# A change to a kernel

A Trainium2 kernel in raw Bass. Each change is traced through the code before it is run; then its result is given, and at the end why.

## The inputs

From the reference program:

~~~python
D_MODEL = 2048
BATCH = 1
SEQ = 256
DEPTH = 2
GRID_W = 64
CTX_LEN = 256
D_MIX = D_MODEL
SGU_WIDTH = D_MIX // 2
SGU_GROUPS = 8
SGU_GROUP_DIM = SGU_WIDTH // SGU_GROUPS
CHUNK = 128
ATTN_WIDTH = D_MIX - SGU_WIDTH
HEAD_DIM = 128
N_Q_HEADS = ATTN_WIDTH // HEAD_DIM
N_KV_HEADS = 2
KV_WIDTH = N_KV_HEADS * HEAD_DIM
Q_BLOCK = 128
ROPE_THETA = 10000.0
EPS = 1e-6
SPLIT_POINTS = (
    SGU_WIDTH,
    2 * SGU_WIDTH,
    3 * SGU_WIDTH,
    3 * SGU_WIDTH + ATTN_WIDTH,
    3 * SGU_WIDTH + ATTN_WIDTH + KV_WIDTH,
    3 * SGU_WIDTH + ATTN_WIDTH + 2 * KV_WIDTH,
)
KV_START = SPLIT_POINTS[3]
KV_END = SPLIT_POINTS[5]
D_IN = SPLIT_POINTS[5] + ATTN_WIDTH
CHUNK_2 = 64
N_EVEN = (DEPTH + 1) // 2
N_ODD = DEPTH // 2
ROPE_THETA_2 = 500000.0
NORM_EPS = 1e-5
A_HEADS = 8
A_HEAD_DIM = 128
A_ROPE_DIM = A_HEAD_DIM // 4
A_NOPE_DIM = A_HEAD_DIM - A_ROPE_DIM
A_V_DIM = 128
A_WIDTH = A_HEADS * A_V_DIM
A_Q_RANK = 512
A_KV_RANK = 256
IDX_HEADS = 16
IDX_DIM = 64
def setup_inputs(seed=0):
    out = dict(first_inputs(seed))
    for name, value in second_inputs(seed + 1).items():
        if name != "x":
            out[name + "_2"] = value
    return out
def setup_inputs(seed=0):
    import zlib
    import numpy as np
    out = dict(_drawn_inputs(seed))
    spreads = {}
    factors = {'ctx': 2.713,
     'norm_w': 3.719,
     'b_mod': 3.207,
     'b_sgu': 5.991,
     'v_norm_w': 7.041,
     'q_norm_w': 8.0,
     'k_norm_w': 8.0,
     'norm_xattn_2': 8.0,
     'norm_mem_2': 8.0,
     'final_norm_2': 23.643,
     'dsa_cq_norm_2': 3.555,
     'dsa_ckv_norm_2': 8.0,
     'dsa_kidx_norm_2': 3.547,
     'rwkv_w2_2': 3.675,
     'rwkv_a0_2': 3.6,
     'rwkv_k_k_2': 117.491,
     'rwkv_k_a_2': 17.704,
     'rwkv_ln_w_2': 25.082,
     'rwkv_ln_b_2': 28.987,
     's5_lam_re_2': 64.0,
     's5_lam_im_2': 22.176,
     's5_log_dt_2': 25.2,
     's5_b_re_2': 30.728,
     's5_b_im_2': 31.28,
     's5_c_re_2': 30.744,
     's5_c_im_2': 31.008,
     's5_b_glu_2': 200.0,
     'norm_ffn_2': 8.0,
     's5_w_glu_2': 38.224,
     'odd_w_in_2': 8.0,
     'odd_w_out_2': 8.0,
     's5_d_2': 8.0}
    for name, (base, spread) in spreads.items():
        noise = np.random.default_rng([zlib.crc32(name.encode()), seed]).standard_normal(out[name].shape)
        drawn = base * np.exp(spread * noise) if base else spread * noise
        out[name] = jnp.asarray(drawn.astype(out[name].dtype))
    for name, factor in factors.items():
        out[name] = (out[name] * factor).astype(out[name].dtype)
    return out
~~~

## The kernel

This version passes the check below. Parts that the changes do not touch are left out, as marked.

~~~python
from contextlib import ExitStack, contextmanager
from collections import defaultdict
import numpy as np
import concourse.bass as bass
from concourse import mybir
from concourse.alu_op_type import AluOpType as ALU
ACT = mybir.ActivationFunctionType
AX = mybir.AxisListType.X
F32 = mybir.dt.float32
F32R = mybir.dt.float32r
I32 = mybir.dt.int32
P = 128
D = 2048
SEQ = 256
TT = SEQ // P
KT = D // P
CH = 512
RING = 8
KS = 2
HD = 128
B1_COLS, B1_HALF = 5632, 1024
EVEN_COLS = 4240
A_COLS = 880
B_W, B_H, B_D = 1024, 16, 64
RC = 32
NRC = SEQ // RC
FFN = 8192
S5_STEP = 64
PAIRS = 64
NEG = -3.0e38
TAKEN = -1.0e38
DECAY = float(np.exp(np.float32(-0.5)))
TWO_PI = 6.283185307179586
def cody_waite():
    c1 = 6.28125
    c2 = float(np.float32(np.round((TWO_PI - c1) * 2**19) / 2**19))
    return c1, c2, float(np.float32(TWO_PI - c1 - c2))
class Eng:
    def __init__(self, e, sem, own):
        self.e, self.sem, self.own = e, sem, own
        self.cnt, self.seen = defaultdict(int), defaultdict(int)
        self.last, self.i, self.slopes = None, None, {}
    def at(self, name, v):
        return v if self.i is None or name not in self.slopes else self.i * self.slopes[name] + v
    def inc(self, ins, name=None):
        name = name or self.own
        ins.then_inc(self.sem(name), 1)
        self.cnt[name] += 1
        self.last = (name, self.cnt[name])
        return ins
    def sync(self):
        self.e.wait_ge(self.sem(self.last[0]), self.at(*self.last))
    def need(self, name, k=1):
        self.seen[name] += k
        self.e.wait_ge(self.sem(name), self.at(name, self.seen[name]))
    def flag(self, name):
        self.sync()
        self.e.nop().then_inc(self.sem(name), 1)
        self.cnt[name] += 1
    @contextmanager
    def loop(self, n, slopes):
        before = {k: self.cnt[k] + self.seen[k] for k in slopes}
# ... lines 63 to 93 left out
    def chunk_slots(self):
        return [min(KS, self.kt - KS * s) for s in range(self.slots)]
class Pair:
    def __init__(self, hi, lo, raw):
        self.hi, self.lo, self.raw = hi, lo, raw
    def at(self, k, n, cols):
        return Pair(*(v[:, k:k + n, cols] for v in (self.hi, self.lo, self.raw)))
    def at_reg(self, k, n, cols):
        return Pair(*(v[:, bass.ds(k, n), cols] for v in (self.hi, self.lo, self.raw)))
    def flat(self):
        return Pair(*(v.rearrange("p k t -> p (k t)") for v in (self.hi, self.lo, self.raw)))
def chunks(first, last):
    return [(c, min(CH, last - c)) for c in range(first, last, CH)]
def two_blocks(nc, I, out, stop=None, dbg=None, dump=()):
    ctx = ExitStack()
    with ctx:
        sems = {}
        def sem(name):
            if name not in sems:
                sems[name] = ctx.enter_context(nc.semaphore(name))
            return sems[name]
        def sb(name, shape, dt=F32):
            return ctx.enter_context(nc.sbuf_tensor(name, shape, dt))
        BIG_W = 30720
        def over_big(name, off, n):
            with ExitStack() as place:
                if off:
                    place.enter_context(nc.sbuf_tensor(name + "_before", [P, off], F32))
                return place.enter_context(nc.sbuf_tensor(name, [P, n], F32R))
# ... lines 123 to 127 left out
        with nc.sbuf_tensor("ring_r", [P, RING, 2, KS, CH], F32R) as ring_r:
# ... lines 129 to 151 left out
        att_s = sb("att_s", [P, 16])
        stage = sb("stage", [P, 2, CH])
        prob = sb("prob", [P, 2, CH])
        prob_t = sb("prob_t", [P, 2, 4, P])
# ... lines 156 to 159 left out
        acc = [ctx.enter_context(nc.psum_tensor(f"acc{i}", [P, CH], F32)) for i in range(4)]
        tp = [ctx.enter_context(nc.psum_tensor(f"tp{i}", [P, CH], F32)) for i in range(4)]
        def dram(name, shape):
            return nc.dram_tensor(name, shape, F32, kind="Internal").ap()
# ... lines 164 to 170 left out
        def shaped(v, *shape):
            if len(shape) == 1:
                return v
            names = "abcd"[:len(shape)]
            return v.rearrange(f"p ({' '.join(names)}) -> p {' '.join(names)}", **dict(zip(names[1:], shape[1:])))
        def view(off, *shape):
            return shaped(big[:, off:off + int(np.prod(shape))], *shape)
        def pair(off, *shape):
            n = int(np.prod(shape))
            hi, lo = pairs[off, n]
            return Pair(shaped(hi[:, :], *shape), shaped(lo[:, :], *shape), view(off + n, *shape))
# ... lines 182 to 201 left out
        HID = [stage, prob]
# ... lines 203 to 209 left out
        CONSTS, ROWS = 15, 2 + len(C1) + len(C2)
        def col(name, n=KT):
            t, at = (cols1, C1[name]) if name in C1 else (cols2, C2[name])
            return t[:, at:at + n]
        def mod_col(layer, cond, part):
            at = ((layer * 2 + cond) * 2 + part) * KT
            return modc[:, at:at + KT]
        W = lambda name, i=None: I[name] if i is None else I[name][i]
        gemms = defaultdict(list)
        MODS = [(l, c) for l in range(2) for c in range(12)]
# ... lines 220 to 263 left out
        ORDER = ["load", "mod", "b1_0", "b1_1", "even", "xat0", "ffn0", "odd", "xat1", "ffn1", "final"]
# ... lines 265 to 272 left out
        def b1_units(layer):
            units, mix = [], mixes[layer]
            for t in ([0, 1, 2, 3] if layer == 0 else [0, 1]):
                keys = [0, 1, 2, 3] if t < 2 else [2, 3]
                for h in range(8):
                    units.append(dict(
                        q=q_t[:, h, t * P:(t + 1) * P], k=k_t[:, h // 4, keys[0] * P:(keys[-1] + 1) * P],
                        v=[kvb[:, j, 256 + (h // 4) * HD:256 + (h // 4 + 1) * HD] for j in keys],
                        out=mix[:, t, B1_HALF + h * HD:B1_HALF + (h + 1) * HD], gated=True, bias=None))
            return units
# ... lines 283 to 288 left out
        def xat_units():
            return [dict(q=xa_qt[:, h, t * P:(t + 1) * P], k=xa_kt[:, h, :],
                         v=[xa_kv[:, j, 512 + h * HD:512 + (h + 1) * HD] for j in range(TT)],
                         out=xa_o[:, t, h * HD:(h + 1) * HD], gated=False, bias=None)
                    for t in range(TT) for h in range(4)]
# ... lines 294 to 316 left out
        def dsa_units():
            return [dict(q=d_qt[:, h, t * P:(t + 1) * P], k=d_kt[:, h, :],
                         v=[d_v[:, j, h * HD:(h + 1) * HD] for j in range(TT)],
                         out=ya[:, t, h * HD:(h + 1) * HD], gated=False, bias=d_bias[:, t, :])
                    for t in range(TT) for h in range(8)]
# ... lines 322 to 348 left out
        s_u = view(16384, TT, D)
        s_C = view(16384, PAIRS, 2, 32)
        s_lam = view(28672, 12, PAIRS)
        s_l2 = view(29440, 2, 2, PAIRS)
        s_car = view(29696, 3, 2, PAIRS)
        s_ld = view(30080, P)
        s_lr = view(30208, 2, P)
        s_br = view(20480, PAIRS, 16)
        s_bi = view(21504, PAIRS, 16)
        s_be = [view(22528 + 2048 * i, PAIRS, 2, 16) for i in range(2)]
        s_cn = [view(26624 + 1024 * i, KT, 64) for i in range(2)]
        s_ce = [view(12288 + 2048 * i, KT, 2, 64) for i in range(2)]
        s_zs = pair(20480, KT, SEQ)
        s_pre = view(12288, KT, SEQ)
        s_sig = view(16384, TT, D)
        block = ctx.enter_context(nc.Block())
        @block.sync
        def _(sp):
            q = 0
            freed, full = 0, 0
            free_at = []
            def load(g, w_cols, s, slot):
                kt = g.chunk_slots()[s]
                src = g.w[s * KS * P:(s * KS + kt) * P, :].rearrange("(q p) n -> p q n", p=P)
                n0, width = w_cols
                sp.dma_start(ring[:, slot, 1, 0:kt, 0:width], src[:, :, bass.ds(n0, width)]) \
                    .then_inc(sem(f"ring_full{slot}"), 16)
            for st in stages:
                for g in gemms[st]:
                    for c in range(g.n):
                        for s in range(g.slots):
                            for j in range(1 + len(g.riders)):
                                if s < g.slots - 1:
                                    freed += 1
                                    free_at.append(("ring_free", freed))
                                else:
                                    free_at.append(("gemm_full", full + (c + 1) * g.tiles + j))
                    full += g.n * g.tiles + len(g.riders)
                    per = g.body * g.slots
                    def plain(c):
                        nonlocal q
                        for s in range(g.slots):
                            for h in [g] + g.riders:
                                if q >= RING:
                                    name, v = free_at[q - RING]
                                    sp.wait_ge(sem(name), v)
                                load(h, (g.cols[c] if h is g else h.cols[0]), s, q % RING)
                                q += 1
                    for c in range(g.lead):
                        plain(c)
                    first = g.lead + (g.body if g.turns else 0)
                    for c in range(g.lead, first):
                        plain(c)
                    if g.turns:
                        with sp.Fori(0, g.turns - 1) as i:
                            for j in range(per):
                                name, v = free_at[q + j - RING]
                                slope = free_at[q + j - RING + per][1] - v if g.turns > 2 else 0
                                sp.wait_ge(sem(name), i * slope + v if slope else v)
                                c, s = first + j // g.slots, j % g.slots
                                load(g, (i * (g.body * CH) + g.cols[c][0], CH), s, (q + j) % RING)
                        q += per * (g.turns - 1)
                    for c in range(g.tail, g.n):
                        plain(c)
            if dbg is not None:
                sp.wait_ge(sem("all_done"), 3)
                for a, b in dump:
                    sp.dma_start(dbg[:, a:b], big[:, a:b]).then_inc(sem("dbg"), 16)
                sp.dma_start(dbg[:, 30000:30128], modc[:, :]).then_inc(sem("dbg"), 16)
                sp.wait_ge(sem("dbg"), 16 * len(dump) + 16)
        @block.gpsimd
        def _(pool):
            L = Eng(pool, sem, "pool_step")
            def dma(dst, src, name):
                with nc.allow_non_contiguous_dma(reason="small constant"):
                    pool.dma_start(dst, src).then_inc(sem(name), 16)
            def row(src, n):
                return src.rearrange("(o n) -> o n", o=1).to_broadcast([P, n])
# ... lines 427 to 519 left out
                def chunk_in(c):
                    for o in range(2):
                        for j, (r, x) in enumerate(((0, 0), (RC, 0), (0, 1))):
                            dma(w_kbv[c % 2][64 * o + r:64 * o + r + RC, x].rearrange("p h d -> p (h d)"),
                                kbv_d[c * RC:(c + 1) * RC, o, j], f"kbv_in{c % 2}")
# ... lines 525 to 570 left out
        def _(pe):
            E = Eng(pe, sem, "pe_step")
# ... lines 573 to 576 left out
            def begin(owner):
                g = len(owners)
                if g >= 4:
                    pe.wait_ge(sem(owners[g - 4][0]), owners[g - 4][1])
                given[owner] += 1
                owners.append((owner, given[owner]))
                return acc[g % 4]
            def mod_product(g, bank, kk, slot, k):
                at = 32 * (kk % 4)
                return pe.matmul(bank[at:at + 32, :], silu_c[:, kk, :], ring[:, slot, 1, k, :], start=(kk < 4), stop=(kk >= g.kt - 4))
            def gemm(g, lhs, hook=None):
# ... lines 588 to 593 left out
                def chunk(c, i, j0, s0):
                    width = g.cols[c][1]
                    for s, kt in enumerate(g.chunk_slots()):
# ... lines 597 to 627 left out
                        for j, r in enumerate(g.riders):
                            u = use + 1 + j
                            pe.wait_ge(sem(f"ring_full{u % RING}"), 16 * (u // RING + 1))
                            if s == 0:
                                r.bank = len(tp_owners) % 4
                                if len(tp_owners) >= 4:
                                    pe.wait_ge(sem(tp_owners[-4][0]), tp_owners[-4][1])
                                tp_owners.append(("act_free", base + g.tiles + j + 1))
                            for k in range(kt):
# ... lines 637 to 642 left out
                if g.turns:
# ... lines 644 to 646 left out
                    if hook:
                        slopes |= {"sq_ready": per_groups, "tp_full": per_groups, "raw_ready": per_groups}
                    with E.loop(g.turns, slopes) as i:
                        for b in range(g.body):
# ... lines 651 to 658 left out
                given["act_free"] += len(g.riders)
            def turn(blocks, freed="tp_free"):
                n = len(tp_owners)
                bank = tp[n % 4]
                if n >= 4:
                    pe.wait_ge(sem(tp_owners[n - 4][0]), tp_owners[n - 4][1])
                tp_given[freed] += 1
                tp_owners.append((freed, tp_given[freed]))
                for j, b in enumerate(blocks):
                    mm = pe.transpose(bank[0:b.shape[-1], j * P:j * P + b.shape[0]], b, ident[0:b.shape[0], 0:b.shape[0]])
                E.inc(mm, "tp_full")
                return tp_owners[-1]
            def turn_all(src, tiles, width, ready=None, freed="raw_ready"):
                if ready:
                    E.need(ready)
                for t in range(tiles):
                    if not ready:
                        E.need("src_ready")
                    for k in range(0, width // P, 4):
                        turn([src(t)[:, (k + j) * P:(k + j + 1) * P] for j in range(min(4, width // P - k))], freed)
            def attend(units):
                n = len(units)
                score_at, turned = {}, {}
                for i in range(n + 2):
                    if i < n:
                        u = units[i]
                        bank = begin("act_free" if u["bias"] is None else "dve_free")
                        score_at[i] = owners[-1]
                        E.inc(pe.matmul(bank[:, 0:u["k"].shape[-1]], u["q"], u["k"], start=True, stop=True), "score_full")
                    if 0 <= i - 1 < n:
                        u = units[i - 1]
                        if u["bias"] is None:
                            pe.wait_ge(sem(score_at[i - 1][0]), score_at[i - 1][1])
                        else:
                            E.need("p_ready")
                        turned[i - 1] = turn([prob[:, (i - 1) % 2, j * P:(j + 1) * P] for j in range(len(u["v"]))])
                    if i >= 2:
                        u = units[i - 2]
                        pe.wait_ge(sem(turned[i - 2][0]), turned[i - 2][1])
                        bank = begin("dve_free")
                        for j, v in enumerate(u["v"]):
                            mm = pe.matmul(bank[:, 0:HD], prob_t[:, (i - 2) % 2, j, :], v,
                                           start=(j == 0), stop=(j == len(u["v"]) - 1))
                        E.inc(mm, "pv_full")
            def feat_lhs(f):
                if isinstance(f, Pair):
                    return lambda k, t: f.at(k, 1, slice(t * P, (t + 1) * P)).flat()
                return lambda k, t: f[:, k, t * P:(t + 1) * P]
            def project(item):
                if item[0] == "rows":
                    pe.wait_ge(sem("rows_in"), 16 * ROWS)
                    turn([rows1, rows2[0:ROWS2, :], rows3[0:64, :]])
                    return
                kind, n = item[0:2]
# ... lines 713 to 725 left out
            if "load" in stages:
                pe.wait_ge(sem("cond_in"), 48)
                turn([rows_c[0:32, :]])
            if "mod" in stages:
                E.need("silu_ready")
                for item in mod_items:
                    project(item)
            def block1(l):
# ... lines 734 to 741 left out
                for g in (0, 4):
                    turn([sgu_raw[:, g + j, :] for j in range(4)])
                E.need("sgu_t_ready")
                for t in range(tiles):
# ... lines 746 to 846 left out
                def heads(owner, products, rows_out=RC, at=0):
                    banks = [begin(owner) for _ in range(2)]
                    for hp in range(8):
                        for o in range(2):
                            terms = products(hp, o)
                            n = terms[0][1].free_size()
                            for j, (lt, rhs) in enumerate(terms):
                                mm = pe.matmul(banks[o][64 * o + at:64 * o + at + rows_out, hp * n:(hp + 1) * n], lt, rhs,
                                               start=(j == 0), stop=(j == len(terms) - 1))
                            if hp == 7:
                                E.inc(mm, "unit_full")
# ... lines 858 to 863 left out
                def within(c):
                    heads("dve_free", lambda hp, o: [(w_bk[ks[o], hp, c, 1, :],
                                                      w_ar[ks[o], hp, c, :, :].rearrange("p a t -> p (a t)"))])
                    heads("dve_free", lambda hp, o: [(w_bk[ks[o], hp, c, 0, :], w_ar[ks[o], hp, c, 1, :])], at=RC)
# ... lines 868 to 929 left out
            def odd():
# ... lines 931 to 935 left out
                def turn_b(c, i):
                    if c == 2:
                        for ri in range(2):
                            E.need("be_ready")
                            for k in range(0, KT, 4):
                                turn([s_be[ri][:, (k + j) * 4:(k + j) * 4 + 4].rearrange("p r g i -> p (r g i)") for j in range(4)])
# ... lines 942 to 945 left out
                NB = SEQ // S5_STEP
                per_bank = CH // S5_STEP
                for b in range(NB + 1):
# ... lines 949 to 959 left out
                    if b == 0:
                        for ri in range(2):
                            for k in range(0, KT, 4):
                                turn([s_ce[ri][:, k + j].rearrange("p g s -> p (g s)") for j in range(4)])
                        E.need("c_ready")
                    if b:
# ... lines 966 to 976 left out
                gemm(g_glu, feat_lhs(s_zs))
                turn_all(lambda t: s_sig[:, t, :], TT, D, "sig_full", "tp_free")
                E.need("feat_ready")
                gemm(g_out, feat_lhs(s_zs))
# ... lines 981 to 984 left out
                even()
            for l in range(2):
                if l == 1 and "odd" in stages:
                    odd()
                if f"xat{l}" in stages:
                    xat(l)
                if f"ffn{l}" in stages:
                    ffn(l)
            if dbg is not None:
                E.flag("all_done")
        @block.scalar
        def _(act):
            E = Eng(act, sem, "act_step")
            f = act.activation
            g_n = 0
            def take(name):
                nonlocal g_n
                E.need(name)
                g_n += 1
                return acc[(g_n - 1) % 4][:, :]
            def skip(name, k):
                nonlocal g_n
                E.seen[name] += k
                g_n += k
            def round_hi(u, i=0, turn=0):
                g, c, s = uses[u] if u < len(uses) else (None, 0, 0)
                if g is None or not g.split:
                    return
                slot, kt, width = u % RING, g.chunk_slots()[s], g.cols[c][1]
                v = 16 * (u // RING + 1)
                act.wait_ge(sem(f"ring_full{slot}"), v if isinstance(i, int) else i * (16 * turn // RING) + v)
                E.inc(f(ring_r[:, slot, 0, 0:kt, 0:width], ring[:, slot, 1, 0:kt, 0:width], ACT.Copy), "w_hi")
            def stream(g, empty=None, counts=(), unroll=False):
                nonlocal g_n
                per = g.body * g.slots
                def chunk(c, i):
                    for s in range(g.slots):
                        if s == g.slots - 1 and empty:
                            empty(c, i)
                        for j in range(1 + len(g.riders)):
                            round_hi(g.q0 + (c * g.slots + s) * (1 + len(g.riders)) + j + RING, i, per)
# ... lines 1026 to 1030 left out
                if turns:
# ... lines 1032 to 1035 left out
                    with E.loop(turns, slopes) as i:
                        for b in range(g.body):
                            chunk(g.lead + b, i)
                    g_n += n * (turns - 1)
                for c in range(g.lead + turns * g.body if turns else 0, g.n):
                    chunk(c, 0)
                if not empty:
                    skip("gemm_full", g.n * g.tiles)
            def evac(g, fn, **kw):
                def empty(c, i):
                    n0, width = g.cols[c][0] - g.cols[0][0], g.cols[c][1]
                    if not isinstance(i, int):
                        n0 = i * (g.body * CH) + n0
                    for t in range(g.tiles):
                        fn(c, bass.ds(n0, width), t, take("gemm_full")[:, 0:width])
                    if g.name[:2] == "up" and c:
                        hi_parts(TT, CH, lambda t, k, n: hidden(c - 1, i, g.body, t))
                stream(g, empty, **kw)
            def hidden(c, i, body, t):
                at = 4 * c if isinstance(i, int) else i * (4 * body) + 4 * c
                return hid_t.at_reg(at, 4, slice(t * P, (t + 1) * P))
            def hi_parts(tiles, width, dst):
                if isinstance(dst, Pair):
                    d = dst
                    dst = lambda t, k, n: d.at(k, n, slice(t * P, (t + 1) * P))
                for t in range(tiles):
                    for k in range(0, width // P, 4):
                        d_ = dst(t, k, min(4, width // P - k))
                        E.need("raw_ready")
                        E.inc(f(d_.hi, d_.raw, ACT.Copy), "hi_ready")
            def copy_to(dst):
                return lambda c, cs, t, bank: E.inc(f(dst[:, t, cs], bank, ACT.Copy), "act_free")
            def square_sums(src, junk, tiles, eps_col):
                for t in range(tiles):
                    E.inc(f(junk(t), src(t), ACT.Square, accum_out=stat[:, t:t + 1]))
                E.sync()
                E.inc(f(stat2[:, 0:tiles], stat[:, 0:tiles], ACT.Sqrt, bias=eps[:, eps_col:eps_col + 1], scale=1.0 / D), "sd_ready")
            def root(n):
                E.need("ms_ready")
                E.inc(f(stat2[:, 0:n], stat[:, 0:n], ACT.Sqrt), "sd_ready")
            def attend(units):
                nonlocal g_n
                n = len(units)
                for i in range(n + 2):
                    if i < n:
                        u, s = units[i], i % 2
                        E.need("nmax_ready")
                        nk = u["k"].shape[-1]
                        if u["bias"] is None:
                            bank = take("score_full")
                            E.inc(f(prob[:, s, 0:nk], bank[:, 0:nk], ACT.Exp, bias=att_s[:, s:s + 1], scale=HD ** -0.5,
                                    accum_out=att_s[:, 2 + s:3 + s]), "act_free")
                        else:
                            skip("score_full", 1)
                            E.inc(f(prob[:, s, 0:nk], prob[:, s, 0:nk], ACT.Exp, bias=att_s[:, s:s + 1],
                                    accum_out=att_s[:, 2 + s:3 + s]), "p_ready")
                    if i >= 2:
                        g_n += 1
            for _ in range(4):
                E.inc(act.nop(), "act_free")
            if "load" in stages:
                def act_dma(dst, src, name):
                    act.dma_start(dst, src).then_inc(sem(name), 16)
                for l in range(2):
                    act_dma(rows3[32 * l:32 * l + 32, :], I["b_mod"][l, 0:2 * D].rearrange("(k p) -> k p", p=P), "rows_in")
                for name, at in C1.items():
                    act_dma(rows1[at:at + 16, :], I[name[:-1] + ("" if name[:-1] == "norm_w" else "_2")][int(name[-1])]
                        .rearrange("(k p) -> k p", p=P), "rows_in")
                src2 = {"norm_ffn0": I["norm_ffn_2"][0], "norm_ffn1": I["norm_ffn_2"][1], "s5_d": I["s5_d_2"][0],
                        "s5_b_glu": I["s5_b_glu_2"][0], "cq": I["dsa_cq_norm_2"][0]}
                for name, at in C2.items():
                    src = I["b_sgu"][int(name[-1])] if "sgu" in name else src2[name].rearrange("(k p) -> k p", p=P)
                    act_dma(rows2[at:at + src.shape[0], :], src, "rows_in")
                E.need("cond_ready")
# ... lines 1110 to 1114 left out
            def project(item, to_mix=None):
# ... lines 1116 to 1118 left out
                if kind == "mod":
                    def keep(c, cs, t, bank):
                        if n >= 2:
                            if MODS[n - 2][1] < 8:
                                E.seen["cols_full"] = max(E.seen["cols_full"], sum(c < 8 for _, c in MODS[:n - 1]))
                                act.wait_ge(sem("cols_full"), E.seen["cols_full"])
                            else:
                                E.need(f"g_out{n % 2}", 64)
                        E.inc(f(mod_s[:, n % 2], bank, ACT.Copy), "act_free")
                        E.flag("mod_chunk" if MODS[n][1] < 8 else "gate_chunk")
                    if n < 8:
                        evac(mods[n], keep)
                    else:
                        E.need("gemm_full")
                        keep(0, 0, 0, tp[mods[n].bank][:, :])
                elif kind == "cols":
                    if MODS[n][1] < 8:
                        nonlocal g_n
                        g_n += 1
                elif kind == "in":
                    evac(n, lambda c, cs, t, bank: to_mix(item[2] + c, cs, t, bank), unroll=True)
                elif kind == "kv":
                    E.need("za_used", 2)
                    evac(n, lambda c, cs, t, bank: E.inc(f(kvb[:, t], bank, ACT.Copy), "act_free"))
                else:
                    evac(n, lambda c, cs, t, bank: E.inc(
# ... lines 1145 to 1194 left out
                def to_hb(c, cs, t, bank):
                    if c == 7 and t == 1:
                        E.need("x_out", 16)
                    E.inc(f(hb[:, t, cs], bank, ACT.Copy), "act_free")
# ... lines 1199 to 1279 left out
                def relu2(c, cs, t, bank):
                    dst = HID[c % 2][:, t]
                    E.inc(f(dst, bank, ACT.Relu), "act_free")
                    E.sync()
                    E.inc(f(dst, dst, ACT.Square), "sq_ready")
# ... lines 1285 to 1289 left out
            def odd():
# ... lines 1291 to 1302 left out
                NB = SEQ // S5_STEP
# ... lines 1304 to 1351 left out
        def _(dve):
            E = Eng(dve, sem, "dve_step")
            g_n, t_n = 0, 0
            def take(name):
                nonlocal g_n
                E.need(name)
                g_n += 1
                return acc[(g_n - 1) % 4][:, :]
            def skip(name, k):
                nonlocal g_n
                E.seen[name] += k
                g_n += k
            def turned():
                nonlocal t_n
                E.need("tp_full")
                t_n += 1
                return tp[(t_n - 1) % 4]
            def tt(out, a, b, op, name=None):
                return E.inc(dve.tensor_tensor(out, a, b, op), name)
            def ts(out, a, s1, s2, op0, op1=None, name=None):
                ins = dve.tensor_scalar(out, a, s1, s2, op0, op1) if op1 is not None else dve.tensor_scalar(out, a, s1, s2, op0)
                return E.inc(ins, name)
            def stt(out, a, s, b, op0, op1, name=None):
                return E.inc(dve.scalar_tensor_tensor(out=out, in0=a, scalar=s, in1=b, op0=op0, op1=op1), name)
            def along(v, n):
                return v.unsqueeze(2).to_broadcast([v.shape[0], v.shape[1], n])
            def over(v, k):
                return v.unsqueeze(1).to_broadcast([v.shape[0], k, v.shape[1]])
            def blocks(v, d):
                return v.rearrange("p (h d) -> p h d", d=d)
            def norm(src, dst, tiles, name="src_ready"):
                E.need("sd_ready")
                E.inc(dve.reciprocal(stat2[:, 0:tiles], stat2[:, 0:tiles]))
                E.sync()
                for t in range(tiles):
                    ts(dst(t), src(t), stat2[:, t:t + 1], None, ALU.mult, name=name)
            def take_lo(u):
                g, c, s = uses[u] if u < len(uses) else (None, 0, 0)
                if g is None or not g.split:
                    return
                slot, kt, width = u % RING, g.chunk_slots()[s], g.cols[c][1]
                E.need("w_hi")
                raw, hi, lo = (r[:, slot, j, 0:kt, 0:width] for r, j in ((ring, 1), (ring_r, 0), (ring_r, 1)))
                tt(lo, raw, hi, ALU.subtract, "w_lo")
            def stream(g, hook=None, counts=(), unroll=False):
                nonlocal g_n, t_n
                per = g.body * g.slots
                def chunk(c, i):
                    for s in range(g.slots):
                        if s == g.slots - 1 and hook:
                            hook(c, i)
                        for j in range(1 + len(g.riders)):
                            take_lo(g.q0 + (c * g.slots + s) * (1 + len(g.riders)) + j + RING)
# ... lines 1405 to 1409 left out
                if turns:
                    n = g.body * g.tiles
                    with E.loop(turns, {"w_hi": per, "w_lo": per} | {name: n for name in counts}) as i:
                        for b in range(g.body):
                            chunk(g.lead + b, i)
                    t_n += n * (turns - 1) if counts else 0
                for c in range(g.lead + turns * g.body if turns else 0, g.n):
                    chunk(c, 0)
                if g.owner == "act_free":
                    skip("gemm_full", g.n * g.tiles)
            def take_rest(d):
                E.need("hi_ready")
                tt(d.lo, d.raw, d.hi, ALU.subtract)
            def turn_split(dst, tiles, width, scale=None, shift=None):
                todo = []
                for t in range(tiles):
                    for k in range(0, width // P, 4):
                        n = min(4, width // P - k)
                        bank = turned()[:, 0:n * P].rearrange("p (k t) -> p k t", t=P)
                        d = dst.at(k, n, slice(t * P, (t + 1) * P))
                        if scale is None:
# ... lines 1431 to 1441 left out
            def turn_evac(dst, tiles, width, scale=None, shift=None):
                for t in range(tiles):
                    for k in range(0, width // P, 4):
                        n = min(4, width // P - k)
                        bank = turned()[:, 0:n * P].rearrange("p (k t) -> p k t", t=P)
                        d = dst[:, k:k + n, t * P:(t + 1) * P]
                        if scale is None:
                            E.inc(dve.tensor_copy(d, bank), "tp_free")
                        else:
                            tt(d, bank, along(scale(t)[:, k:k + n], P), ALU.mult, "tp_free")
                        if shift is not None:
                            E.sync()
                            tt(d, d, along(shift(t)[:, k:k + n], P), ALU.add)
                E.flag("feat_ready")
            def residual(g, done=True):
                def add(c, i):
                    for t in range(g.tiles):
                        bank = take("gemm_full")
                        x = x4[:, t, c * CH:(c + 1) * CH]
                        tt(x, x, bank[:, :], ALU.add, "dve_free")
                stream(g, add)
                if done:
                    E.flag("x_ready")
            def means(out, src, heads, d, sq):
                tt(sq, src, src, ALU.mult)
                E.sync()
                E.inc(dve.tensor_reduce(out, blocks(sq, d), AX, ALU.add))
            def attend(units):
                nonlocal g_n
                n = len(units)
                pending = {}
                for i in range(n + 2):
                    if i < n:
                        u, s = units[i], i % 2
                        nk = u["k"].shape[-1]
                        if u["bias"] is None:
                            E.need("score_full")
                            bank = acc[g_n % 4]
                            g_n += 1
                            E.inc(dve.tensor_reduce(att_s[:, 4 + s:5 + s], bank[:, 0:nk], AX, ALU.max))
                            E.sync()
                            ts(att_s[:, s:s + 1], att_s[:, 4 + s:5 + s], -HD ** -0.5, None, ALU.mult, name="nmax_ready")
                        else:
                            bank = take("score_full")
                            stt(prob[:, s, 0:nk], bank[:, 0:nk], HD ** -0.5, u["bias"], ALU.mult, ALU.add, "dve_free")
                            E.sync()
                            E.inc(dve.tensor_reduce(att_s[:, 4 + s:5 + s], prob[:, s, 0:nk], AX, ALU.max))
                            E.sync()
                            ts(att_s[:, s:s + 1], att_s[:, 4 + s:5 + s], -1.0, None, ALU.mult, name="nmax_ready")
                    if 0 <= i - 1 < n:
                        u = units[i - 1]
                        w = len(u["v"])
                        E.inc(dve.tensor_copy(prob_t[:, (i - 1) % 2, 0:w, :],
                                              turned()[:, 0:w * P].rearrange("p (k t) -> p k t", t=P)), "tp_free")
                        E.sync()
                        E.inc(dve.reciprocal(att_s[:, 6 + (i - 1) % 2:7 + (i - 1) % 2], att_s[:, 2 + (i - 1) % 2:3 + (i - 1) % 2]))
                    if i >= 2:
                        u, s = units[i - 2], i % 2
                        bank = take("pv_full")
                        E.sync()
                        if u["gated"]:
                            stt(u["out"], bank[:, 0:HD], att_s[:, 6 + s:7 + s], u["out"], ALU.mult, ALU.mult, "dve_free")
                        else:
                            ts(u["out"], bank[:, 0:HD], att_s[:, 6 + s:7 + s], None, ALU.mult, name="dve_free")
                E.sync()
            def wrap(ang, r, rc):
                c1, c2, c3 = cody_waite()
                magic = 12582912.0
                top = 3.1415925
                ts(rc, ang, 1.0 / TWO_PI, magic, ALU.mult, ALU.add)
                E.sync()
                ts(rc, rc, -magic, None, ALU.add)
                E.sync()
                stt(r, rc, -c1, ang, ALU.mult, ALU.add)
                for c in (c2, c3):
                    E.sync()
                    stt(r, rc, -c, r, ALU.mult, ALU.add)
                E.sync()
                ts(rc, r, TWO_PI / 4, TWO_PI / 2, ALU.add, ALU.is_gt)
                E.sync()
                ts(rc, rc, -TWO_PI, TWO_PI / 4, ALU.mult, ALU.add)
                E.sync()
                tt(rc, rc, r, ALU.add)
                E.sync()
                for v in (r, rc):
                    ts(v, v, top, -top, ALU.min, ALU.max)
            if "load" in stages:
                E.inc(dve.memset(silu_c[:, :, :], 0.0))
                E.inc(dve.memset(eps[:, 0:1], 1e-6))
                E.inc(dve.memset(eps[:, 1:2], 1e-5))
                E.inc(dve.memset(eps[:, 2:3], 64e-5))
                E.inc(dve.tensor_copy(cond[:, :], turned()[:, 0:2 * KT]), "tp_free")
                E.flag("cond_ready")
                dve.wait_ge(sem("consts"), 16 * CONSTS)
# ... lines 1536 to 1545 left out
            def project(item, hook=None):
                nonlocal t_n
                if item[0] == "rows":
                    bank = turned()
                    E.inc(dve.tensor_copy(cols1[:, :], bank[:, 0:P]))
                    E.inc(dve.tensor_copy(cols2[:, 0:ROWS2], bank[:, P:P + ROWS2]))
                    E.inc(dve.tensor_copy(cols3[:, :], bank[:, 2 * P:2 * P + 64]), "tp_free")
                    E.sync()
                    return
# ... lines 1555 to 1586 left out
                def gate_u(c, i):
                    for t in range(tiles if c in (4, 5) else 0):
                        E.need("za_ready")
                        m = mix[:, t, (c - 4) * CH:(c - 3) * CH]
                        tt(m, m, stage[:, ((c - 4) * tiles + t) % 2], ALU.mult, "za_used")
# ... lines 1592 to 1616 left out
                    E.inc(dve.tensor_copy(sgu_t[:, h * 4:h * 4 + 4], turned()[:, :].rearrange("p (k t) -> p k t", t=P)), "tp_free")
# ... lines 1618 to 1671 left out
                def add_gated(c, i):
                    for t in range(tiles):
                        bank = take("gemm_full")
                        cs = slice(c * CH, (c + 1) * CH)
                        tt(stage[:, t % 2], bank[:, :], gate[:, t // 2, cs], ALU.mult, "dve_free")
                        E.sync()
                        tt(x4_b1[:, t, cs], x4_b1[:, t, cs], stage[:, t % 2], ALU.add)
                stream(g_out, add_gated, unroll=True)
                E.flag("x_ready")
            def rotate(v1, v2, cos, sin, tmp, n, d):
                q = [tmp[:, j * n * d:(j + 1) * n * d].rearrange("p (h d) -> p h d", d=d) for j in range(4)]
                tt(q[0], v1, over(cos, n), ALU.mult)
                tt(q[1], v2, over(sin, n), ALU.mult)
                tt(q[2], v2, over(cos, n), ALU.mult)
                tt(q[3], v1, over(sin, n), ALU.mult)
                E.sync()
                tt(v1, q[0], q[1], ALU.subtract)
                tt(v2, q[2], q[3], ALU.add)
                E.sync()
# ... lines 1691 to 1736 left out
                    E.inc(dve.tensor_copy(d_ckt[:, :, cs], sq(turned(), 2)), "tp_free")
# ... lines 1738 to 1740 left out
                    E.inc(dve.tensor_copy(d_krt[0:32, cs], bank[0:32, P:2 * P]), "tp_free")
# ... lines 1742 to 1795 left out
            def rwkv():
# ... lines 1797 to 1817 left out
                    E.inc(dve.tensor_copy(w_lt[0:64, 0:2], bank[0:64, 0:2 * P].rearrange("p (k t) -> p k t", t=P)), "tp_free")
# ... lines 1819 to 1861 left out
                            E.inc(dve.tensor_copy(dst[:, h * 4:h * 4 + 4, t * 4:t * 4 + 4, j, :], bank), "tp_free")
# ... lines 1863 to 1866 left out
                    E.inc(dve.tensor_copy(w_lt[0:32, 3], bank[0:32, P:2 * P]), "tp_free")
# ... lines 1868 to 1893 left out
                def within(c):
                    G = w_G[c % 2]
                    for o in range(2):
                        bank = take("unit_full")[rs[o], :].rearrange("p (h a t) -> p h a t", a=2, t=RC)
                        for a, m in ((0, strict), (1, upto)):
                            tt(G[rs[o], :, a, :], bank[:, :, a, :], m(o, 8), ALU.mult, "dve_free" if a else None)
                    for o in range(2):
                        bank = take("unit_full")[us[o], 0:8 * RC]
                        tt(G[us[o], :, 1, :], blocks(bank, RC), over(mask32[us[o], RC:], 8), ALU.mult, "dve_free")
                    E.flag("G_ready")
# ... lines 1904 to 1919 left out
                                E.inc(dve.tensor_copy(dst, bank), "dve_free")
# ... lines 1921 to 1985 left out
                    def hidden(c, i):
                        at = 4 * (c - 1)
                        if c == 0:
                            return
                        if not isinstance(i, int):
                            at = i * (4 * g_up.body) + at
                        parts = [hid_t.at_reg(at, 4, slice(t * P, (t + 1) * P)) for t in range(TT)]
                        for d in parts:
                            bank = turned()[:, :].rearrange("p (k t) -> p k t", t=P)
                            E.inc(dve.tensor_copy(d.raw, bank), "raw_ready")
                        for d in parts:
                            take_rest(d)
# ... lines 1998 to 2001 left out
            def odd():
# ... lines 2003 to 2007 left out
                E.inc(dve.tensor_copy(lam(1), bank[:, P:P + PAIRS]), "tp_free")
# ... lines 2009 to 2049 left out
                E.need("s5_in", 64)
                t1, t2 = (x[:, :, :].rearrange("p a b -> p (a b)").rearrange("p (r i) -> p r i", i=16) for x in (stage, prob))
                for ri in range(2):
                    E.inc(dve.memset(s_be[ri], 0.0))
# ... lines 2054 to 2063 left out
                def take_b(c, i):
                    if c == 2:
                        E.need("x_out", 16)
                        for ri in range(2):
                            for k in range(0, KT, 4):
                                E.inc(dve.tensor_copy(s_B[:, k:k + 4, ri, :], turned()[:, :].rearrange("p (k t) -> p k t", t=P)), "tp_free")
                        E.flag("b_ready")
                stream(g_in, take_b)
                turn_evac(s_ut, TT, D)
                for ri in range(2):
                    for k in range(0, KT, 4):
                        E.inc(dve.tensor_copy(s_C[:, 4 * k:4 * k + 16, ri, :],
                                              turned()[:, :].rearrange("p (k c) -> p k c", c=32)), "tp_free")
                E.flag("c_ready")
                NB = SEQ // S5_STEP
                re_im, carry = s_car[:, 0:2], s_car[:, 2]
                def step(h, prev):
                    halves = [slice(0, PAIRS // 2), slice(PAIRS // 2, PAIRS)]
                    for k in halves:
                        both = prev[:, :, k].unsqueeze(1).to_broadcast([P, 2, 2, PAIRS // 2])
                        dve.wait_ge(sem("dve_step"), E.at("dve_step", E.cnt["dve_step"] - 1))
                        tt(re_im[:, :, :, k], both, s_l2[:, :, :, k], ALU.mult)
                    for k in halves:
                        dve.wait_ge(sem("dve_step"), E.at("dve_step", E.cnt["dve_step"] - 1))
                        tt(h[:, :, k], h[:, :, k], re_im[:, 0, :, k], ALU.add)
                    for k in halves:
                        dve.wait_ge(sem("dve_step"), E.at("dve_step", E.cnt["dve_step"] - 1))
                        tt(h[:, :, k], h[:, :, k], re_im[:, 1, ::-1, k], ALU.add)
                def scan(buf, t0, t1):
                    for t in range(t0, t1):
                        step(buf[:, t], buf[:, t - 1])
                part = 8
                per_bank = CH // S5_STEP
                for b in range(NB + 1):
                    if b < NB:
                        skip("unit_full", 2 * KT * S5_STEP * 4 // CH)
                        buf = s_h[b % 2]
                        E.need("bu_ready")
                        if b:
                            step(buf[:, 0], carry)
                        scan(buf, 1, part)
                    if b:
                        ts_ = slice((b - 1) * S5_STEP, b * S5_STEP)
                        for h, k0 in enumerate(range(0, KT, per_bank)):
                            y = stage[:, h].rearrange("p (k t) -> p k t", t=S5_STEP)
                            ks = slice(k0, k0 + per_bank)
                            if b >= 2:
# ... lines 2111 to 2116 left out
                    if b < NB:
                        scan(buf, part, S5_STEP)
                        E.sync()
                        E.inc(dve.tensor_copy(carry, buf[:, S5_STEP - 1]))
# ... lines 2121 to 2127 left out
                for t in range(TT):
                    for k in range(0, KT, 4):
                        bank = turned()[:, :].rearrange("p (k t) -> p k t", t=P)
                        tt(s_pre[:, k:k + 4, t * P:(t + 1) * P], bank, along(col("s5_b_glu")[:, k:k + 4], P), ALU.add, "tp_free")
                E.flag("pre_gate")
                for k in range(0, KT, 4):
# ... lines 2134 to 2162 left out
_INS = ["x", "c", "ctx", "c_ctx", "norm_w", "w_mod", "b_mod", "w_in", "w_sgu", "b_sgu", "v_norm_w", "q_norm_w",
# ... lines 2164 to 2170 left out
def constants():
# ... lines 2172 to 2180 left out
    c["mask32"] = np.tile(m, (P // RC, 1))
# ... lines 2182 to 2185 left out
    sign = np.tile(np.repeat([-1.0, 1.0], 32), 2)
# ... lines 2187 to 2192 left out
def kernel(**inputs):
    import concourse.bacc as bacc
    from concourse.bass_utils import run_bass_kernel_spmd
    nc = bacc.Bacc("TRN2", target_bir_lowering=False, num_devices=1)
    arrays = {n: np.ascontiguousarray(inputs[n]) for n in _INS}
    arrays |= {"const_" + n: a for n, a in constants().items()}
    aps = {n: nc.dram_tensor("in_" + n, a.shape, mybir.dt.from_np(a.dtype), kind="ExternalInput").ap()
           for n, a in arrays.items()}
    out = nc.dram_tensor("out_x", (1, SEQ, D), F32, kind="ExternalOutput").ap()
    two_blocks(nc, aps, out)
    r = run_bass_kernel_spmd(nc, [{"in_" + n: a for n, a in arrays.items()}], core_ids=[0])
    return r.results[0]["out_x"]
~~~

## The check

Each version is built for the chip and then run in the instruction-level simulator with its race detector on. The run must end, and the outputs must be finite and agree with the reference within bounds. A version can fail by a data race, a semaphore race, a deadlock, NaN or inf, wrong values, a read of memory that it has not written, or a refusal by the build. The simulator fills memory that was never written with NaN and refuses most reads of bytes that still belong to an earlier tile.

## Change 1, to the kernel above

~~~diff
--- before.py
+++ after.py
@@ -361,6 +361,7 @@
         s_zs = pair(20480, KT, SEQ)
         s_pre = view(12288, KT, SEQ)
         s_sig = view(16384, TT, D)
+        prob_turns = []
         block = ctx.enter_context(nc.Block())
         @block.sync
         def _(sp):
@@ -691,7 +692,8 @@
                             pe.wait_ge(sem(score_at[i - 1][0]), score_at[i - 1][1])
                         else:
                             E.need("p_ready")
-                        turned[i - 1] = turn([prob[:, (i - 1) % 2, j * P:(j + 1) * P] for j in range(len(u["v"]))])
+                        prob_turns.append((len(tp_owners) % 4, E.cnt["tp_full"] + 1))
+                        turned[i - 1] = turn([prob[:, (i - 1) % 2, j * P:(j + 1) * P] for j in range(len(u["v"]))], "prob_turned")
                     if i >= 2:
                         u = units[i - 2]
                         pe.wait_ge(sem(turned[i - 2][0]), turned[i - 2][1])
@@ -997,6 +999,7 @@
             E = Eng(act, sem, "act_step")
             f = act.activation
             g_n = 0
+            turn_n = 0
             def take(name):
                 nonlocal g_n
                 E.need(name)
@@ -1074,7 +1077,7 @@
                 E.need("ms_ready")
                 E.inc(f(stat2[:, 0:n], stat[:, 0:n], ACT.Sqrt), "sd_ready")
             def attend(units):
-                nonlocal g_n
+                nonlocal g_n, turn_n
                 n = len(units)
                 for i in range(n + 2):
                     if i < n:
@@ -1089,8 +1092,17 @@
                             skip("score_full", 1)
                             E.inc(f(prob[:, s, 0:nk], prob[:, s, 0:nk], ACT.Exp, bias=att_s[:, s:s + 1],
                                     accum_out=att_s[:, 2 + s:3 + s]), "p_ready")
+                    if 0 <= i - 1 < n:
+                        w = len(units[i - 1]["v"]) * P
+                        bank, count = prob_turns[turn_n]
+                        turn_n += 1
+                        act.wait_ge(sem("tp_full"), count)
+                        if i >= 3:
+                            E.need("pv_full")
+                        E.inc(f(prob_t[:, (i - 1) % 2].rearrange("p k t -> p (k t)")[:, 0:w], tp[bank][:, 0:w], ACT.Copy), "prob_turned")
                     if i >= 2:
                         g_n += 1
+                E.seen["pv_full"] += min(n, 2)
             for _ in range(4):
                 E.inc(act.nop(), "act_free")
             if "load" in stages:
@@ -1467,9 +1479,8 @@
                 E.sync()
                 E.inc(dve.tensor_reduce(out, blocks(sq, d), AX, ALU.add))
             def attend(units):
-                nonlocal g_n
+                nonlocal g_n, t_n
                 n = len(units)
-                pending = {}
                 for i in range(n + 2):
                     if i < n:
                         u, s = units[i], i % 2
@@ -1489,20 +1500,17 @@
                             E.sync()
                             ts(att_s[:, s:s + 1], att_s[:, 4 + s:5 + s], -1.0, None, ALU.mult, name="nmax_ready")
                     if 0 <= i - 1 < n:
-                        u = units[i - 1]
-                        w = len(u["v"])
-                        E.inc(dve.tensor_copy(prob_t[:, (i - 1) % 2, 0:w, :],
-                                              turned()[:, 0:w * P].rearrange("p (k t) -> p k t", t=P)), "tp_free")
-                        E.sync()
-                        E.inc(dve.reciprocal(att_s[:, 6 + (i - 1) % 2:7 + (i - 1) % 2], att_s[:, 2 + (i - 1) % 2:3 + (i - 1) % 2]))
+                        E.need("tp_full")
+                        t_n += 1
+                        E.inc(dve.reciprocal(att_s[:, 8 + (i - 1) % 4:9 + (i - 1) % 4], att_s[:, 2 + (i - 1) % 2:3 + (i - 1) % 2]))
                     if i >= 2:
-                        u, s = units[i - 2], i % 2
+                        u, r = units[i - 2], 8 + (i - 2) % 4
                         bank = take("pv_full")
                         E.sync()
                         if u["gated"]:
-                            stt(u["out"], bank[:, 0:HD], att_s[:, 6 + s:7 + s], u["out"], ALU.mult, ALU.mult, "dve_free")
+                            stt(u["out"], bank[:, 0:HD], att_s[:, r:r + 1], u["out"], ALU.mult, ALU.mult, "dve_free")
                         else:
-                            ts(u["out"], bank[:, 0:HD], att_s[:, 6 + s:7 + s], None, ALU.mult, name="dve_free")
+                            ts(u["out"], bank[:, 0:HD], att_s[:, r:r + 1], None, ALU.mult, name="dve_free")
                 E.sync()
             def wrap(ang, r, rc):
                 c1, c2, c3 = cody_waite()
@@ -2092,7 +2100,7 @@
                 def scan(buf, t0, t1):
                     for t in range(t0, t1):
                         step(buf[:, t], buf[:, t - 1])
-                part = 8
+                part = 9
                 per_bank = CH // S5_STEP
                 for b in range(NB + 1):
                     if b < NB:
~~~

### Trace

1. The hunks, in order.
 - `prob_turns = []` is a build-time list shared by the engine bodies.
 - PE `attend` appends `(len(tp_owners) % 4, E.cnt["tp_full"] + 1)` and gives the prob turn the owner `prob_turned`, a new semaphore, in place of `tp_free`.
 - ACT gets `turn_n`, a copy `tp[bank]` -> `prob_t[:, (i-1) % 2]` incrementing `prob_turned`, waits on `tp_full` and `pv_full`, and a correction of `E.seen["pv_full"]`.
 - DVE loses its copy of the turn and the sync after it, keeps `E.need("tp_full")` and `t_n += 1`, and writes its reciprocal into `att_s` columns 8..11 instead of 6..7.
 - `part` goes from 8 to 9 in the S5 scan.

2. Does ACT see a filled `prob_turns`? PE's body stands before the scalar body, and `block.scalar` code already reads a value that the PE body sets (`mods[n].bank`, from `r.bank`). Each PE `attend` appends n entries, one per i in 1..n, and ACT pops one under the same condition `0 <= i - 1 < n`. The order of stages within ACT is partly left out; the two sides meet the same score units through `score_full`, so the calls pair up. Unit 0's entry carries the `len(tp_owners) % 4` that `turn` computes on the next line, so the bank agrees.

3. Is the recorded count the turn's own `tp_full` value? `E.inc(mm, "tp_full")` raises `cnt` by one, so `cnt + 1` taken just before is exact outside loops. For `xat1`, turns inside the FFN loop come first. The slope `"tp_full": per_groups` is given to `E.loop`; the rest of `loop` and lines 651-658 are left out. `Eng.sync` waits for `self.last`, built from `cnt`, as an absolute value outside loops, so `cnt` is designed as a running total. The wait is absolute on a semaphore that the printed code increments only from PE, so no other increment can meet it.

4. Owner bookkeeping. `turn` raises `tp_given["prob_turned"]` to k for the k-th prob turn, and ACT's k-th copy raises the semaphore to k. The declaration of `tp_given` is in lines 573-576, left out; it is already indexed by both `tp_free` and `raw_ready`. `tp_free` loses the same number of gifts and increments, so later `tp_free` targets still match. A later turn on that bank waits for `prob_turned` k, meaning ACT's read is complete. PE therefore never writes the bank during the ACT read, which closes the PSUM collision in that direction; `tp_full` closes the other. DVE no longer touches the bank.

5. `prob_t` reuse, ACT against PE. Slots alternate by unit.
 - i=1 writes slot 0 (unit 0) and i=2 writes slot 1 (unit 1), no `pv_full` wait.
 - i=3 writes slot 0 for unit 2: `E.need("pv_full")` asks one more, which is unit 0's product, slot 0's last reader.
 - i=4 asks two, unit 1. i=n asks n-2, unit n-3, the last reader of unit n-1's slot.
 After that `E.seen["pv_full"] += min(n, 2)` brings the total to (n-2)+2 = n; the printed unit lists have 8 or more units, so the formula holds.

6. May the next attend's first two copies overtake the last two products of the previous one? ACT at i=0 needs `nmax_ready` from DVE, whose previous attend ran `take("pv_full")` for every unit before that point. Both products have thus completed before ACT reaches i=1. The missing wait is supplied by this chain.

7. Read after write on `prob_t`: PE waits `turned[i-2]`, now the pair (`prob_turned`, k), before the product of unit i-2, and the increment rides on the ACT copy itself. PE receives the right owner because `turn` returns `tp_owners[-1]`.

8. Does removing the DVE copy drop an ordering for `prob`? ACT's Exp of unit 2 overwrites slot 0, read by PE's transposes of unit 0. DVE still runs `E.need("tp_full")` for unit 0 at i=1 and posts `nmax_ready` for unit 2 at i=2, which ACT awaits. With a bias, the DVE `stt` writing `prob` slot 0 at i=2 also follows that wait. Protection survives in both branches.

9. Row sums and negated maxima. DVE's reciprocal for unit i-1 reads column 2+(i-1)%2. PE transposed that unit only after `act_free` (or `p_ready`) from the Exp that wrote it, and DVE saw the transpose's `tp_full`. ACT rewrites the column for unit i+1 after `nmax_ready` for i+1; before that post DVE reduces and `E.sync()`s on `dve_step`, a count that includes the reciprocal. Column i%2 is rewritten at DVE trip i after `tp_full` of unit i-2, hence after its Exp read it.

10. Is the removed DVE sync missed? The Trainium skill's VectorE page warns that a [P,1] statistic used by the next operation is stale without a semaphore wait. At trip i the reciprocal of unit i-1 is the last increment, and `E.sync()` before the multiply covers it; the multiply reads unit i-2's column, whose reciprocal was issued earlier, so that sync covers it too. Trip n+1 has no reciprocal, but unit n-1's was synced in trip n. Trips: unit 0 writes column 8 at i=1, read at i=2; unit 1 column 9; unit 4 returns to column 8 at i=5, well after. All fit in `att_s` [P, 16]. Whether left-out lines keep anything in columns 8..11 across an attend cannot be seen; nothing printed does.

11. Cycle test. PE trip i: score i, turn i-1, then product i-2 after copy i-2. ACT trip i: Exp i, then copy i-1 after turn i-1 and product i-3. DVE trip i: max i, `tp_full` of i-1, product i-2. Copy i-1 depends on PE trips i-1 and i only before product i-2. Product i-2 depends on copy i-2, ACT trip i-1. Exp i needs DVE trip i, which needs product i-3, which needs copy i-3 at ACT trip i-2. Every edge points backward. Accumulator banks: in a fresh sequence s0,s1,s2,pv0,s3,pv1, s3 waits for Exp 0 and pv1 for Exp 1 (with a bias, for the DVE `stt` of units 0 and 1), pv2 for the DVE read of pv0. The last trips n and n+1 add no scores and drain. No cycle.

12. Operands. ACT reads fp32 PSUM `[:, 0:w]`, w = 256 to 512, within one 2 KiB bank, and writes SBUF `prob_t` seen as `p (k t)`, contiguous with matching width. ACT may read PSUM. Copy sits in every table set, by the Trainium skill's ScalarE page. `g_n` on ACT still steps for products. `t_n` is now declared nonlocal on DVE and steps once per turn, so later `turned()` banks remain aligned.

13. `part = 9`. Scans become `scan(buf, 1, 9)` and `scan(buf, 9, 64)`: steps 1..8 and 9..63, each once. Step 9 reads `buf[:, 8]`, whose halves were the latest scan writes; the cnt-1 wait covers the first half and the next such wait the second, exactly as at the old split, apart from lines 2111-2116 left out. Output work of block b-1 only moves one step later, and no printed line of another engine depends on the split.

14. Weighing. The riskiest new access is ACT's overwrite of `prob_t` while PE may still read it; `if i >= 3: E.need("pv_full")` closes it within a call, and the `nmax_ready` chain closes it between calls. Residual doubt lies in unseen loop counting and unseen users of the `att_s` columns. The forecast is a pass.

Verdict before the run: it passes the check (chance of passing: 88 in 100).

### Result

The version passed the check.

## Why change 1 passed

A near version failed with a data race:

~~~text
RaceCondition: Single-core race (core 0)
WRITE(att_s) without proper synchronization with prior op READ(att_s) which is DVE instruction #482, but this WRITE is only synchronized with DVE instructions through #481.
[cut]
~~~

From that version to this one:

~~~diff
--- before.py
+++ after.py
@@ -1503,13 +1503,13 @@
                         E.need("tp_full")
                         t_n += 1
-                        E.inc(dve.reciprocal(att_s[:, 6 + (i - 1) % 2:7 + (i - 1) % 2], att_s[:, 2 + (i - 1) % 2:3 + (i - 1) % 2]))
+                        E.inc(dve.reciprocal(att_s[:, 8 + (i - 1) % 4:9 + (i - 1) % 4], att_s[:, 2 + (i - 1) % 2:3 + (i - 1) % 2]))
                     if i >= 2:
-                        u, s = units[i - 2], i % 2
+                        u, r = units[i - 2], 8 + (i - 2) % 4
                         bank = take("pv_full")
                         E.sync()
                         if u["gated"]:
-                            stt(u["out"], bank[:, 0:HD], att_s[:, 6 + s:7 + s], u["out"], ALU.mult, ALU.mult, "dve_free")
+                            stt(u["out"], bank[:, 0:HD], att_s[:, r:r + 1], u["out"], ALU.mult, ALU.mult, "dve_free")
                         else:
-                            ts(u["out"], bank[:, 0:HD], att_s[:, 6 + s:7 + s], None, ALU.mult, name="dve_free")
+                            ts(u["out"], bank[:, 0:HD], att_s[:, r:r + 1], None, ALU.mult, name="dve_free")
                 E.sync()
             def wrap(ang, r, rc):
~~~

The easiest place to break is the write-after-read on the reciprocal column in DVE `attend`. The old `prob_t` copy and its following `E.sync()` stood between one trip's multiply and the next reciprocal, and both are gone. The near version kept two columns. At trip n the reciprocal of unit n-1 then wrote the column that the multiply of unit n-3 had read at trip n-1. For i < n the max reduction and its `E.sync()` come between them; at trip n there is no score, so only `E.need("tp_full")` remains, and that follows from PE and ACT work, not from the multiply.

The message fits. The `E.sync()` before a multiply waits for the reciprocal just issued, likely #481. The multiply is likely READ #482, and the next reciprocal the WRITE. The message does not name the pair, but the differing lines point to it.

With `8 + (i - 1) % 4`, trip n's write meets the multiply of unit n-5, issued at trip n-3. The `E.sync()` before the multiply of trip n-1 waits for that trip's reciprocal, issued after that multiply. Between calls the closing `E.sync()` serves. That a wait covers earlier DVE instructions is read from the message's "through #481". That four columns suffice comes from the code and this run.

On a chip. No chip run of this version is shown, and a pass in the simulator leaves that open.

The trace in hindsight. Step 10 came nearest to deciding the case, but it tested the removed sync only as a read after write. The write after read got just "unit 4 returns to column 8 at i=5, well after". The trip numbers are right (unit 0's multiply is at i=2), but distance in program order is no wait; the `E.sync()` at i=4, on unit 3's reciprocal, closes it. Trip n, which has no reduction, was not examined, so the trace would have passed two columns as well. Steps 2, 3, 4, 10 and 13 leaned on left-out lines; the simulator pass settles these doubts for this build: counts across loops, pairing of `prob_turns`, and use of columns 8 to 11.

To carry over. When a copy and its sync leave a pipelined loop, look for the wait between each small buffer's last reader and its next writer, above all in the drain trips where the head of the body is skipped.
